# A change to a kernel

A Trainium2 kernel in raw Bass. Each change is traced through the code before it is run; then its result is given, and at the end why.

## The inputs

From the reference program:

~~~python
D_MODEL = 2048
BATCH = 1
SEQ = 256
DEPTH = 1
DEC_BATCH = 8
DEC_SEQ = 4
PAST_LEN = 2048
PAGE_SIZE = 128
N_HEADS = 16
HEAD_DIM = 64
ATTN_WIDTH = N_HEADS * HEAD_DIM
POOL_WIDTH = D_MODEL - ATTN_WIDTH
IN_WIDTH = 3 * ATTN_WIDTH + POOL_WIDTH
POOL_WINDOWS = (2, 4, 8, 16)
N_POOL_GROUPS = len(POOL_WINDOWS)
POOL_GROUP_WIDTH = POOL_WIDTH // N_POOL_GROUPS
POOL_BUF = max(POOL_WINDOWS) - 1
DILATED = ((128, 1), (512, 4), (2048, 16))
MAX_WINDOW = max(w for w, _ in DILATED)
QBLOCK = 128
NUM_BUCKETS = 32
MAX_DISTANCE = MAX_WINDOW
N_GROUPS = 4
EXPERTS_PER_GROUP = 4
N_EXPERTS = N_GROUPS * EXPERTS_PER_GROUP
TOP_K_INNER = 2
D_EXPERT = 512
EPS = 1e-6
SCALE = HEAD_DIM ** -0.5
NEG_INF = -1e30
kernel_name = 'hymba_pool_dilated_hmoe_step'
_drawn_inputs = setup_inputs
def setup_inputs(seed: int = 0) -> dict:
    key = jax.random.key(seed)
    ks = jax.random.split(key, 24)
    win_buf = min(MAX_WINDOW, PAST_LEN)
    nrm = jax.random.normal
    def w(k, shape, fan_in):
        return nrm(k, shape, jnp.float32) * fan_in ** -0.5
    return {
        'x_prompt': nrm(ks[0], (BATCH, SEQ, D_MODEL), jnp.float32),
        'x_sample': nrm(ks[1], (DEC_BATCH, DEC_SEQ, D_MODEL), jnp.float32),
        'cache_k': nrm(ks[2], (DEPTH, DEC_BATCH, win_buf, N_HEADS, HEAD_DIM), jnp.float32),
        'cache_v': nrm(ks[3], (DEPTH, DEC_BATCH, win_buf, N_HEADS, HEAD_DIM), jnp.float32),
        'state_pool': nrm(ks[4], (DEPTH, DEC_BATCH, POOL_BUF, POOL_WIDTH), jnp.float32),
        'rel_bias': 0.5 * nrm(ks[5], (NUM_BUCKETS, N_HEADS), jnp.float32),
        'ln1_w': 1.0 + 0.1 * nrm(ks[6], (DEPTH, D_MODEL), jnp.float32),
        'w_in': w(ks[7], (DEPTH, D_MODEL, IN_WIDTH), D_MODEL),
        'q_norm_w': 1.0 + 0.1 * nrm(ks[8], (DEPTH, HEAD_DIM), jnp.float32),
        'k_norm_w': 1.0 + 0.1 * nrm(ks[9], (DEPTH, HEAD_DIM), jnp.float32),
        'w_pool': w(ks[10], (DEPTH, N_POOL_GROUPS, POOL_GROUP_WIDTH, POOL_GROUP_WIDTH), POOL_GROUP_WIDTH),
        'pool_scale': 1.0 + 0.1 * nrm(ks[11], (DEPTH, POOL_WIDTH), jnp.float32),
        'w_o': w(ks[12], (DEPTH, D_MODEL, D_MODEL), D_MODEL),
        'ln2_w': 1.0 + 0.1 * nrm(ks[13], (DEPTH, D_MODEL), jnp.float32),
        'w_router_group': w(ks[14], (DEPTH, D_MODEL, N_GROUPS), D_MODEL),
        'b_router_group': 0.01 * nrm(ks[15], (DEPTH, N_GROUPS), jnp.float32),
        'w_router_expert': w(ks[16], (DEPTH, D_MODEL, N_EXPERTS), D_MODEL),
        'b_router_expert': 0.01 * nrm(ks[17], (DEPTH, N_EXPERTS), jnp.float32),
        'w_gate': w(ks[18], (DEPTH, N_EXPERTS, D_MODEL, D_EXPERT), D_MODEL),
        'w_up': w(ks[19], (DEPTH, N_EXPERTS, D_MODEL, D_EXPERT), D_MODEL),
        'w_down': w(ks[20], (DEPTH, N_EXPERTS, D_EXPERT, D_MODEL), D_EXPERT),
    }
def setup_inputs(seed=0):
    import zlib
    import numpy as np
    out = dict(_drawn_inputs(seed))
    spreads = {}
    factors = {'q_norm_w': 2.925, 'b_router_group': 64.0, 'b_router_expert': 9.675}
    for name, (base, spread) in spreads.items():
        noise = np.random.default_rng([zlib.crc32(name.encode()), seed]).standard_normal(out[name].shape)
        drawn = base * np.exp(spread * noise) if base else spread * noise
        out[name] = __import__('jax').numpy.asarray(drawn.astype(out[name].dtype))
    for name, factor in factors.items():
        out[name] = (out[name] * factor).astype(out[name].dtype)
    return out
~~~

## The kernel

This version passes the check below. Parts that the changes do not touch are left out, as marked.

~~~python
from contextlib import ExitStack
import math
import numpy as np
import concourse.bass as bass
from concourse import mybir
from concourse.alu_op_type import AluOpType as ALU
F32 = mybir.dt.float32
I32 = mybir.dt.int32
ACT = mybir.ActivationFunctionType
AX = mybir.AxisListType
P = 128
D = 2048
DC = D // P
SEQ, DEC_B, DEC_T, PAST = 256, 8, 4, 2048
NS = DEC_B * DEC_T
TOK = SEQ + NS
CHUNKS = [(0, 128), (128, 128), (256, 32)]
H, HD = 16, 64
PAIRS = H // 2
AW = H * HD
PW = D - AW
IN_W = 3 * AW + PW
TILE = 512
POOL_W = (2, 4, 8, 16)
BUF = 15
GW = PW // 4
NB = 32
EPS = 1e-6
SCALE = HD ** -0.5
NEG = -1e30
FE = 512
NG, EPG = 4, 4
NE = NG * EPG
SLOTS = 6
SLOT = 4096
NEAR = 128
MID = 96
FAR = 96
GV = 5
KEYS = NEAR + MID + FAR + NS
PASSES = 3
def counted(dist):
    d = np.asarray(dist)
    n = ((d <= 128).astype(int) + ((d <= 512) & (d % 4 == 0)) + ((d <= 2048) & (d % 16 == 0)))
    return np.where(d >= 0, n, 0)
def bucket(dist):
    d = np.maximum(np.asarray(dist), 1)
    df = d.astype(np.float32)
    large = 16 + (np.log(df / np.float32(16)) / np.float32(math.log(2048 / 16)) * np.float32(16)).astype(np.int32)
    return np.where(np.asarray(dist) < 16, np.maximum(dist, 0), np.minimum(large, NB - 1))
def log_count(dist):
    n = counted(dist)
    return np.where(n > 0, np.log(np.maximum(n, 1)), NEG).astype(np.float32)
# ... lines 54 to 76 left out
    rows, l = np.arange(SEQ)[:, None], np.arange(SEQ)[None]
# ... lines 78 to 105 left out
class Steps:
    def __init__(self, eng, sem):
        self.eng, self.sem, self.n = eng, sem, 0
        self.turn = None
    def did(self, ins):
        ins.then_inc(self.sem, 1)
        self.n += 1
    def settle(self):
        self.eng.wait_ge(self.sem, self.n if self.turn is None else self.turn + self.n)
    def begin(self, turn, per):
        self.outer, self.per = self.n, per
        self.turn, self.n = turn * per, self.n
    def end(self, turns):
        assert self.n - self.outer == self.per, (self.n - self.outer, self.per)
        self.turn, self.n = None, self.outer + self.per * turns
def hybrid_layer(nc, a, o):
    ctx = ExitStack()
    with ctx:
        build(nc, a, o, ctx)
def build(nc, a, o, ctx):
    def sb(name, shape, dt=F32):
        return ctx.enter_context(nc.sbuf_tensor(name, shape, dt))
    def sem(name):
        return ctx.enter_context(nc.semaphore(name))
    ring = sb("ring", [P, SLOTS, SLOT])
    HT = sb("HT", [P, DC * TOK])
    X = sb("X", [P, 3 * D])
    Z = sb("Z", [P, 3 * IN_W])
    eye2 = sb("eye2", [P, 2 * P])
    small = sb("small", [P, 16 + 16 + 128 + 8 + 16 * 20 + 20 + 64 + 16])
    E = sb("E", [64, KEYS - NS + DEC_B * NS])
    Qbd = sb("Qbd", [P, 520])
    qTs = sb("qTs", [P, PAIRS, NS])
    stage = sb("stage", [P, 6, 256])
    stat = sb("stat", [P, 160])
    pidx = sb("pidx", [P, 40], I32)
    gS = sb("gS", [H, 384])
    gates = sb("gates", [P, 80])
    PS = ctx.enter_context(nc.psum_tensor("PS", [P, 8, TILE], F32))
    hT = HT[:, :].rearrange("p (c t) -> p c t", t=TOK)
    x_rows = X[:, :].rearrange("p (c d) -> p c d", d=D)
# ... lines 147 to 156 left out
    state = X[0:DEC_B * BUF, 2048:3072]
    dT = X[:, 3072:3072 + 4 * TOK].rearrange("p (b c t) -> p b c t", b=2, t=TOK)
    KT = X[:, 0:1280].rearrange("p (a n) -> p a n", n=NEAR + NS)
    SB = X[0:64, 1280:1280 + KEYS]
    PTn, PTw = X[:, 1632:1696], X[0:NS, 1696:1760]
    PTb = [X[0:MID, 1760 + 320 * n:2080 + 320 * n] for n in range(2)]
    SF = [X[0:MID, 2400 + 64 * n:2464 + 64 * n] for n in range(2)]
    OS = X[0:64, 3296:4320]
    PP = X[:, 4320:5088].rearrange("p (b n) -> p b n", b=2)
    PPT = X[:, 5088:5856].rearrange("p (b n) -> p b n", b=2)
    st_q, st_k, st_v = (stage[:, n, :].rearrange("p (c n) -> p c n", c=2) for n in range(3))
    qTz = [stage[:, 3, :], stage[:, 4, :]]
    kTp = stage[:, 5, :]
    zTs = stage[:, :, :].rearrange("p a b -> p (a b)")[:, 0:2 * TOK].rearrange("p (b t) -> p b t", b=2)
    near_k, near_v = z[:, 0, 3 * AW:IN_W], z[:, 1, 3 * AW:IN_W]
    T = ring[:, 4, :].rearrange("p (h n) -> p h n", h=H)
    EC = KEYS - NS + DEC_B * NS
# ... lines 174 to 180 left out
    R = X[:, 5264:5264 + 460]
    LG = X[0:20, 5728:5728 + TOK]
    Pm = Z[:, 2048:3200].rearrange("p (c k n) -> p c k n", c=3, k=3)
    GT = gates[:, 0:70].rearrange("p (n v) -> p n v", v=GV)
    GS = [gates[:, 70 + GV * n:70 + GV * (n + 1)] for n in range(2)]
    HTG = [HT[:, n * 2048:(n + 1) * 2048].rearrange("p (c t) -> p c t", t=P) for n in range(2)]
    XG = [X[:, n * D:(n + 1) * D] for n in range(2)]
    HN = Z[:, 0:2048]
    SIL, HID = Z[:, 3200:3712], Z[:, 3712:4224]
    HIDT = Z[:, 4224:4736].rearrange("p (f t) -> p f t", t=P)
    g_scr = nc.dram_tensor("g_scr", (H, 384), F32).ap()
    q_scr = nc.dram_tensor("q_scr", (NS, AW), F32).ap()
    x1_scr = nc.dram_tensor("x1_scr", (TOK, D), F32).ap()
    landed = [sem(f"landed{s}") for s in range(SLOTS)]
# ... lines 195 to 198 left out
    dve_step, act_step = sem("dve_step"), sem("act_step")
# ... lines 200 to 202 left out
    proj_done, z_moved, zT_moved, zT_turned = (sem(n) for n in ("proj_done", "z_moved", "zT_moved", "zT_turned"))
# ... lines 204 to 209 left out
    mid_done, far_done, sf_turned, pads_ready = sem("mid_done"), sem("far_done"), sem("sf_turned"), sem("pads_ready")
# ... lines 211 to 214 left out
    qbd_ready, p_negmax, p_norm, s_negmax, s_inv, diag = (
        sem(n) for n in ("qbd_ready", "p_negmax", "p_norm", "s_negmax", "s_inv", "diag"))
# ... lines 217 to 232 left out
    def load_columns(sp, w_t, col, par):
        for half in range(2):
            s = 2 * par + half
            sp.dma_start(ring[:, s, :].rearrange("p (c n) -> p c n", n=TILE),
                         w_t[:, half * 8:half * 8 + 8, bass.ds(col, TILE)]).then_inc(landed[s], 16)
    FIRST_BANKS = (7, 0, 1, 2)
    block = ctx.enter_context(nc.Block())
    LOADS_P1, LOADS_AT, LOADS_WO = 4, 8, 2
    BASE_AT, BASE_WO = LOADS_P1, LOADS_P1 + LOADS_AT
    BASE_MOE = [BASE_WO + LOADS_WO] * 4 + [1, 2 + DEC_B]
    @block.sync
    def _(sp):
        sp.dma_start(x_rows[:, 0:2, :], xp_t).then_inc(x_in, 16)
        sp.dma_start(x_rows[0:NS, 2, :], xs_t).then_inc(x_in, 16)
        sp.dma_start(ring[:, 5, 0:384 + 2 * EC], a["c_bias"]).then_inc(landed[5], 16)
        for par in range(2):
            load_columns(sp, w_in_t, par * TILE, par)
        with sp.Fori(1, 4) as i:
            for par in range(2):
                sp.wait_ge(proj_done, 8 * i + (4 * par - 4))
                load_columns(sp, w_in_t, (2 * i + par) * TILE, par)
        sp.wait_ge(bias_moved, 3)
        sp.dma_start(ring[:, 5, 0:1792], a["c_pool"]).then_inc(landed[5], 16)
        sp.dma_start(ring[:, 5, 1792:3840].rearrange("p (g c e) -> p g c e", g=4, c=2),
                     a["w_pool"][0].rearrange("g (c p) e -> p g c e", p=P)).then_inc(state_in, 16)
        sp.wait_ge(h_turned, 12)
        sp.dma_start(state, a["state_pool"][0].rearrange("b r n -> (b r) n")).then_inc(state_in, 16)
        def keys_in(s, i):
            rows = a["cache_k" if s < 2 else "cache_v"][0, bass.ds(i, 1)]
            if s % 2 == 0:
                sp.dma_start(ring[0:MID, s, :], rows[:, PAST - 512:PAST - NEAR].rearrange(
                    "a (p j) h d -> p (a j h d)", j=4)).then_inc(landed[s], 16)
            else:
                sp.dma_start(ring[0:FAR, s, :].rearrange("p (j n) -> p j n", j=4),
                             rows[:, 0:PAST - 512].rearrange("a (p j) h d -> p (a j) (h d)", j=16)[:, 0:4, :]
                             ).then_inc(landed[s], 16)
        def near_rows(name, i):
            return a[name][0, bass.ds(i, 1), PAST - NEAR:PAST].rearrange("a p h d -> p (a h d)")
        def queries_in(i):
            sp.dma_start(ring[0:MID, 5, :].unsqueeze(1), q_scr.rearrange("(b t) n -> b (t n)", t=DEC_T)[
                bass.ds(i, 1), :].unsqueeze(0).to_broadcast([MID, 1, SLOT])).then_inc(landed[5], 16)
        def turn_loads(i, first=False, last=False):
            def free(which, n):
                sp.wait_ge(h_turned, 12)
                sp.wait_ge(which, n)
            if not first:
                free(kt_turned, 2 * i)
            sp.dma_start(near_k, near_rows("cache_k", i)).then_inc(near_in, 16)
            if not first:
                free(near_v_used, i)
            sp.dma_start(near_v, near_rows("cache_v", i)).then_inc(near_v_in, 16)
            if not last:
                free(mid_done, i + 1)
                keys_in(0, i + 1)
            if not first:
                free(used[2], i)
            else:
                free(proj_done, 32)
            keys_in(2, i)
            if not last:
                free(far_done, i + 1)
                queries_in(i + 1)
                sp.wait_ge(h_turned, 12)
                keys_in(1, i + 1)
            if not first:
                free(used[3], i)
            keys_in(3, i)
        sp.wait_ge(proj_done, 28)
        keys_in(0, 0)
        keys_in(1, 0)
        sp.wait_ge(q_stored, 16)
        sp.wait_ge(y_done, 8)
        queries_in(0)
        sp.wait_ge(stored, 16 * 5)
        sp.wait_ge(pstored, 16 * 9)
        turn_loads(0, first=True)
        with sp.Fori(1, DEC_B - 1) as i:
            turn_loads(i)
        turn_loads(DEC_B - 1, last=True)
        for par, frees in enumerate(((mid_done, far_done), (used[2], used[3]))):
            for which in frees:
                sp.wait_ge(which, DEC_B)
            load_columns(sp, w_o_t, par * TILE, par)
        sp.wait_ge(used[3], DEC_B)
        sp.wait_ge(pO, PAIRS + 1)
        sp.wait_ge(stage_ready, 3 * PAIRS)
# ... lines 319 to 323 left out
        for par in range(2):
# ... lines 325 to 328 left out
        def experts(it, par8):
            def up(k):
                wg, wu = (a[n][0, bass.ds(par8 * 8 + k, 1)].rearrange("a (c p) n -> p (a c) n", p=P)
                          for n in ("w_gate", "w_up"))
                for s, w, half, freed, n in ((4, wg, 0, used[4], 1), (5, wg, 1, gate_done, 1),
                                             (0, wu, 0, used[0], 1), (1, wu, 1, up_done, 1)):
                    if s == 0:
                        sp.wait_ge(wo_done, 12)
                    sp.wait_ge(freed, it * 8 + (n + k))
                    sp.dma_start(ring[:, s, :].rearrange("p (c n) -> p c n", n=TILE),
                                 w[:, half * 8:half * 8 + 8, :]).then_inc(landed[s], 16)
            def down(k):
                wd = a["w_down"][0, bass.ds(par8 * 8 + k, 1)].rearrange("a (f p) n -> p (a f) n", p=P)
                sp.wait_ge(wo_done, 16)
                for s, half, freed, n in ((2, 0, used[2], 8), (3, 1, down_done, 1)):
                    sp.wait_ge(freed, it * 8 + (n + k))
                    sp.dma_start(ring[:, s, :].rearrange("p (f n) -> p f n", n=D),
                                 wd[:, half * 2:half * 2 + 2, :]).then_inc(landed[s], 16)
            up(0)
            for k in range(8):
# ... lines 349 to 360 left out
    def _(pool):
        pool.dma_start(o["pool_sample"][0, :, 0:BUF - DEC_T, :], a["state_pool"][0, :, DEC_T:BUF, :]).then_inc(pstored, 16)
        pool.wait_ge(normed, 2)
        pool.dma_start(q_scr, z[0:NS, 2, 0:AW]).then_inc(q_stored, 16)
        pool.wait_ge(normed, 4)
        for n, name in ((1, "k"), (2, "v")):
            if n == 2:
                pool.wait_ge(z_moved, 3 + 18)
            pool.dma_start(o[f"{name}_prompt"][0, 0].rearrange("(c p) h d -> p c (h d)", p=P),
                           z[:, 0:2, n * AW:(n + 1) * AW]).then_inc(stored, 16)
            pool.dma_start(o[f"{name}_sample"][0].rearrange("b t h d -> (b t) (h d)"),
                           z[0:NS, 2, n * AW:(n + 1) * AW]).then_inc(stored, 16)
        pool.wait_ge(z_moved, 3 + 24)
        pool.dma_start(o["pool_prompt"][0, 0], z[P - BUF:P, 1, 3 * AW:IN_W]).then_inc(stored, 16)
        for b in range(DEC_B):
            pool.dma_start(o["pool_sample"][0, b, BUF - DEC_T:BUF, :],
                           z[b * DEC_T:(b + 1) * DEC_T, 2, 3 * AW:IN_W]).then_inc(pstored, 16)
        with pool.Fori(0, PAIRS) as i:
            pool.wait_ge(pT, i + 1)
            for n, dst in ((0, st_q), (1, st_k), (2, st_v)):
                if n == 2:
                    pool.wait_ge(pO, i + 1)
                pool.tensor_copy(dst, z[:, 0:2, bass.ds(i * P + n * AW, P)]).then_inc(stage_ready, 1)
        def stage_rows(col, target, n, nth):
            at = 29 + 2 * n + target
            pool.tensor_copy(pidx[:, at:at + 1], pidx[:, bass.ds(col + 14 * target, 1)]).then_inc(idx_copied, 1)
            pool.wait_ge(idx_copied, nth)
        def gather(n):
            pool.indirect_dma_start(
                out=XG[n], out_offset=None, in_=x1_scr,
                in_offset=bass.IndirectOffsetOnAxis(ap=pidx[:, 29 + 2 * n:30 + 2 * n], axis=0),
            ).then_inc(gathered[n], 16)
        def experts(it):
            for n in range(2):
# ... lines 395 to 399 left out
                pool.indirect_dma_start(
                    out=o["y"], out_offset=bass.IndirectOffsetOnAxis(ap=pidx[:, 30 + 2 * n:31 + 2 * n], axis=0),
                    in_=XG[n], in_offset=None).then_inc(scattered[n], 16)
                stage_rows(it * 2 + (n + 2), 0, n, it * 4 + (2 * n + 4))
                pool.wait_ge(scattered[n], it * 16 + 16)
# ... lines 405 to 444 left out
        def block_out(i, q, done, turn0):
            act.wait_ge(done, 8 * i + (q + 1))
            act.wait_ge(zT_turned, 8 * i + (8 * turn0 + q + 1))
            act.activation(zTs[:, q % 2, :], PS[:, q % 2, 0:TOK], ACT.Copy).then_inc(zT_moved, 1)
        def z_out(i):
            for q in range(8):
                block_out(i, q, proj_done, 0)
                if q in (4, 7):
                    par = q // 7
                    act.wait_ge(zT_turned, 8 * i + (4 * par + 6))
                    for k, (t0, m) in enumerate(CHUNKS):
                        act.activation(z[0:m, k, bass.ds(i * 2 * TILE + par * TILE, TILE)],
                                       PS[0:m, 2 + k, :], ACT.Copy).then_inc(z_moved, 1)
        def head_roots(w):
            for part in range(2):
                act.wait_ge(root_in, 3 + 2 * w + part)
                v = stat[:, 16:48] if part == 0 else stat[0:NS, 48:64]
                act.activation(v, v, ACT.Sqrt).then_inc(roots, 1)
# ... lines 463 to 494 left out
            def prompt_exp(par):
                act.wait_ge(p_negmax, i * 2 + (par + 1))
                for q, (c0, c1) in enumerate(((0, 128), (128, 384))):
                    act.activation(PP[:, par, c0:c1], PS[:, 2 + par, c0:c1], ACT.Exp,
                                   bias=stat[:, 68 + 4 * par + q:69 + 4 * par + q],
                                   accum_out=stat[:, 76 + 4 * par + q:77 + 4 * par + q]).then_inc(p_exp, 1)
            def prompt_turned(par):
                act.wait_ge(pPT, i * 2 + (par + 1))
                act.activation(PPT[:, par, :], PS[:, par, 0:384], ACT.Copy).then_inc(ppt_moved, 1)
            def prompt_scaled(par):
                act.wait_ge(p_inv, i * 2 + (par + 1))
                for q, (c0, c1) in enumerate(((0, 128), (128, 384))):
                    act.activation(PP[:, par, c0:c1], PP[:, par, c0:c1], ACT.Identity,
                                   scale=stat[:, 88 + 2 * par + q:89 + 2 * par + q]).then_inc(p_norm, 1)
# ... lines 509 to 555 left out
            def sil(k):
                act.wait_ge(gate_done, it * 8 + (k + 2))
                act.activation(SIL, PS[:, 0, :], ACT.Silu).then_inc(sil_ready, 1)
            def turned(k):
                act.wait_ge(hidT_done, it * 8 + (k + 1))
                act.activation(HIDT, PS[:, 2, :].rearrange("p (f t) -> p f t", t=P), ACT.Copy).then_inc(hidT_moved, 1)
# ... lines 562 to 577 left out
    def _(pe):
        def mm(out, lhsT, rhs, start, stop):
            return pe.matmul(out, lhsT, rhs, start=start, stop=stop, skip_group_check=True)
        def turn_rows(rows, moved0):
            for n in range(12):
                k, g = n // 4, n % 4
                m = CHUNKS[k][1]
                if n >= 2:
                    pe.wait_ge(h_moved, moved0 + n - 1)
                for q in range(4):
                    c = 4 * g + q
                    ins = pe.transpose(PS[:, 6 + n % 2, q * m:(q + 1) * m], rows[0:m, k, c * P:(c + 1) * P],
                                       eye[0:m, 0:m])
                ins.then_inc(h_turned, 1)
# ... lines 592 to 596 left out
        pe.wait_ge(const_in, 32)
        pe.wait_ge(landed[5], 16)
        mm(PS[0:H, 0, 0:384], relP, c_one, True, True).then_inc(bias_mm, 1)
        for n, (c0, c1) in enumerate(((0, 320), (320, EC))):
# ... lines 601 to 605 left out
        def column_block(i, q, done, moved, base, turn0):
            def turn_block(q):
                pe.wait_ge(zT_moved, 8 * i + (8 * turn0 + q + 3))
                if q % 4 == 0:
                    pe.wait_ge(moved, 6 * i + (3 * (q // 4) + 3))
                for k, (t0, m) in enumerate(CHUNKS):
                    ins = pe.transpose(PS[0:m, 2 + k, (q % 4) * P:(q % 4 + 1) * P], zTs[:, q % 2, t0:t0 + m], eye)
                ins.then_inc(zT_turned, 1)
            pe.wait_ge(zT_moved, 8 * i + (8 * turn0 + q + 1))
            for half in range(2):
                s = 2 * (q // 4) + half
                if q % 4 == 0:
                    pe.wait_ge(landed[s], 16 * i + 16 * (base + 1))
                w = ring[:, s, :].rearrange("p (c n) -> p c n", n=TILE)
                for c in range(8):
                    cc = half * 8 + c
                    ins = mm(PS[:, q % 2, 0:TOK], w[:, c, (q % 4) * P:(q % 4 + 1) * P], hT[:, cc, :],
                             cc == 0, cc == DC - 1)
            ins.then_inc(done, 1)
            if q:
                turn_block(q - 1)
            if q == 7:
                turn_block(7)
        with pe.Fori(0, 4) as i:
            for q in range(8):
                column_block(i, q, proj_done, z_moved, 0, 0)
        pe.wait_ge(normed, 4)
        for w in range(2):
            for pair in range(PAIRS):
                ins = pe.transpose(PS[:, 6, w * 256 + pair * NS:w * 256 + (pair + 1) * NS],
                                   z[0:NS, 2, w * AW + pair * P:w * AW + (pair + 1) * P], eye[0:NS, 0:NS])
        ins.then_inc(sT_done, 1)
        pe.wait_ge(z_moved, 3 + 24)
        pe.wait_ge(landed[5], 32)
        pe.wait_ge(state_in, 32)
        def windows(g):
            for ch in range(2):
                if g >= 2:
                    pe.wait_ge(d_moved, 2 * (g - 2) + ch + 1)
                u0 = 3 * AW + g * GW + ch * P
                bank = PS[:, 2 * (g % 2) + ch, :]
                mm(bank[:, 0:256], z[:, 0, u0:u0 + P], c_pool[:, g * 256:(g + 1) * 256], True, False)
                mm(bank[:, 128:256], z[:, 1, u0:u0 + P], c_pool[:, 1024 + g * 128:1152 + g * 128], False, True)
                mm(bank[:, 256:288], state[:, g * GW + ch * P:g * GW + (ch + 1) * P],
                   c_pool[0:DEC_B * BUF, 1536 + g * 32:1568 + g * 32], False, False)
                mm(bank[:, 256:288], z[0:NS, 2, u0:u0 + P],
                   c_pool[0:NS, 1664 + g * 32:1696 + g * 32], False, True).then_inc(d_done, 1)
        def group_map(g):
            pe.wait_ge(d_moved, 2 * g + 2)
            for eh in range(2):
                if g:
                    pe.wait_ge(y_moved, 2 * (g - 1) + eh + 1)
                for ch in range(2):
                    ins = mm(PS[:, 4 + eh, 0:TOK], wpool[:, g, ch, eh * P:(eh + 1) * P], dT[:, g % 2, ch, :],
                             ch == 0, ch == 1)
                ins.then_inc(y_done, 1)
        windows(0)
        for g in range(4):
            if g < 3:
                windows(g + 1)
            group_map(g)
        pe.wait_ge(landed[4], 16)
        pe.wait_ge(y_moved, 8)
        pe.wait_ge(sT_moved, 2)
        pe.wait_ge(d_moved, 8)
        with pe.Fori(0, PAIRS) as i:
            pe.wait_ge(const_in, 32)
            pe.wait_ge(mid_done, i + 1)
            pe.wait_ge(near_in, i * 16 + 16)
            for pair in range(PAIRS):
# ... lines 676 to 683 left out
            ins.then_inc(pT, 1)
            pe.wait_ge(qbd_ready, i * 2 + 2)
            for pair in range(PAIRS):
                if pair % 4 == 0:
# ... lines 688 to 692 left out
            pe.wait_ge(const_in, 32)
            pe.wait_ge(far_done, i + 1)
            pe.transpose(PS[0:64, 5, MID:MID + FAR], SF[1], eye[0:FAR, 0:FAR]).then_inc(sf_turned, 1)
            pe.wait_ge(qk_moved, i * 3 + 3)
            pe.wait_ge(po_moved, i + 1)
# ... lines 698 to 715 left out
            def outputs(probs, values, start=False, stop=False):
                for vh in range(2):
                    ins = mm(PS[0:64, 6 + vh, :], probs, values[:, vh * TILE:(vh + 1) * TILE], start, stop)
                return ins
            pe.wait_ge(pts_moved, i * 4 + 2)
            outputs(PTw, z[0:NS, 2, 2 * AW:3 * AW], start=True)
            pe.wait_ge(near_v_in, i * 16 + 16)
            outputs(PTn, near_v).then_inc(near_v_used, 1)
            def strided_outputs(n):
                pe.wait_ge(pts_moved, i * 4 + (n + 3))
                pe.wait_ge(landed[2 + n], i * 16 + 16 * (BASE_AT + 1))
                for j in range(4):
                    ins = outputs(PTb[n][:, j * 64:(j + 1) * 64], ring[0:MID, 2 + n, j * AW:(j + 1) * AW],
                                  stop=n == 1 and j == 3)
                ins.then_inc(used[2 + n], 1)
                return ins
            strided_outputs(0)
# ... lines 733 to 750 left out
        pe.wait_ge(po_moved, PAIRS + 1)
        pe.wait_ge(diag, 2 + 2 + 2 * DEC_B)
        def x1_block(c):
            pe.wait_ge(wo_moved, 3 * (c // 4) + 6)
            if c >= 2:
                pe.wait_ge(x1_moved, c - 1)
            for k, (t0, m) in enumerate(CHUNKS):
                ins = pe.transpose(PS[:, 6 + c % 2, t0:t0 + m], z[0:m, k, c * P:(c + 1) * P], eye[0:m, 0:m])
            ins.then_inc(x1_turned, 1)
        def router_block(c):
            pe.wait_ge(x1_moved, c + 1)
            ins = mm(PS[0:20, 5, 0:TOK], wr[:, c, :], x1T[:, c, :], c == 0, c == DC - 1)
            if c == DC - 1:
                ins.then_inc(rl_done, 1)
# ... lines 765 to 783 left out
        def pass_tables(c):
            for what, (sem_in, n_in, col0, n_col) in enumerate(((pm_ready, 3 * c + 3, 160, 8),
                                                                (gates_ready, 1, 232, 20))):
                pe.wait_ge(sem_in, n_in)
                bank = 6 if what == 0 else 5
                for k in range(3):
                    ins = mm(PS[:, bank, 64 + n_col * c:64 + n_col * (c + 1)], Pm[:, c, k, :],
                             R[:, col0 + n_col * k:col0 + n_col * (k + 1)], k == 0, k == 2)
                ins.then_inc(idx_done, 1)
        pass_tables(0)
        def experts(it):
            def up(k, bank, slot0, done):
                for half in range(2):
                    s = slot0 + half
                    pe.wait_ge(landed[s], it * 128 + 16 * (BASE_MOE[s] + k + 1))
                    w = ring[:, s, :].rearrange("p (c n) -> p c n", n=TILE)
                    for c in range(8):
                        cc = half * 8 + c
                        ins = mm(PS[:, bank, :], HTG[k // 4][:, cc, :], w[:, c, :], cc == 0, cc == DC - 1)
                    if half == 0:
                        ins.then_inc(used[s], 1)
                ins.then_inc(done, 1)
            def gate(k):
                if k:
                    pe.wait_ge(sil_ready, it * 8 + k)
                up(k, 0, 4, gate_done)
            def raise_(k):
                if k:
                    pe.wait_ge(hid_ready, it * 8 + k)
                up(k, 1, 0, up_done)
            def turn_hidden(k):
                pe.wait_ge(hid_ready, it * 8 + (k + 1))
                for f in range(4):
                    ins = pe.transpose(PS[:, 2, f * P:(f + 1) * P], HID[:, f * P:(f + 1) * P], eye)
                ins.then_inc(hidT_done, 1)
            def down(k):
# ... lines 820 to 822 left out
                for half in range(2):
                    s = 2 + half
                    pe.wait_ge(landed[s], it * 128 + 16 * (BASE_MOE[s] + k + 1))
                    w = ring[:, s, :].rearrange("p (f n) -> p f n", n=D)
                    for f in range(2):
# ... lines 828 to 834 left out
            def turn_part(j):
                if j % 4 == 0:
                    pe.wait_ge(hn_ready, it * 2 + (j // 4 + 2))
                pe.wait_ge(htg_moved, it * 8 + (j + 4))
                rows_part(7, j % 4)
# ... lines 840 to 854 left out
        def rows_part(bank, r):
            for q in range(4):
                c = 4 * r + q
                ins = pe.transpose(PS[:, bank, q * P:(q + 1) * P], HN[:, c * P:(c + 1) * P], eye)
            ins.then_inc(htg_turned, 1)
# ... lines 860 to 873 left out
    def _(dve):
        steps = Steps(dve, dve_step)
        did, settle = steps.did, steps.settle
# ... lines 877 to 879 left out
        def rms_rows(src, dst, n):
            dve.wait_ge(squares, 3 * n)
            dve.tensor_scalar(stat[:, 4:7], stat[:, 0:3], 1.0 / D, EPS, ALU.mult, ALU.add).then_inc(root_in, 1)
            dve.wait_ge(roots, 1 if n == 1 else 6)
            did(dve.reciprocal(stat[:, 8:11], stat[:, 4:7]))
            settle()
            for k, (t0, m) in enumerate(CHUNKS):
                dve.tensor_scalar(dst[0:m, k, 0:D], src[0:m, k, 0:D], stat[0:m, 8 + k:9 + k], None,
                                  ALU.mult).then_inc(h_rows, 1)
        def columns_out(gain, turned0):
            for n in range(12):
                k, g = n // 4, n % 4
                t0, m = CHUNKS[k]
                dve.wait_ge(h_turned, turned0 + n + 1)
                dve.tensor_tensor(hT[:, 4 * g:4 * g + 4, t0:t0 + m],
                                  PS[:, 6 + n % 2, 0:4 * m].rearrange("p (c t) -> p c t", c=4),
                                  gain[:, 4 * g:4 * g + 4].unsqueeze(2).to_broadcast([P, 4, m]),
                                  ALU.mult).then_inc(h_moved, 1)
# ... lines 898 to 901 left out
        for n, (c0, c1) in enumerate(((0, 320), (320, EC))):
            dve.tensor_tensor(E[:, c0:c1], PS[0:64, 1 + n, 0:c1 - c0], c_mask[:, c0:c1], ALU.add).then_inc(bias_moved, 1)
        dve.memset(Qbd[:, :], 0.0).then_inc(bias_moved, 1)
        columns_out(ln1T, 0)
        for w in range(2):
            dve.wait_ge(z_moved, 9 + 6 * w)
            for part, (m, k0, k1, s0) in enumerate(((P, 0, 2, 16), (NS, 2, 3, 48))):
                nk = k1 - k0
# ... lines 910 to 916 left out
                settle()
                dve.tensor_scalar(sums, sums, 1.0 / HD, EPS, ALU.mult, ALU.add).then_inc(root_in, 1)
                dve.wait_ge(roots, 2 + 2 * w + part)
                did(dve.reciprocal(sums, sums))
                settle()
                did(dve.tensor_tensor(v4, v4, sums.rearrange("p (c h) -> p c h", h=H).unsqueeze(3).to_broadcast(
                    [m, nk, H, HD]), ALU.mult))
                settle()
                dve.tensor_tensor(v4, v4, qkw[0:m, w, :].unsqueeze(1).unsqueeze(1).to_broadcast([m, nk, H, HD]),
                                  ALU.mult).then_inc(normed, 1)
        for g in range(4):
            for ch in range(2):
                dve.wait_ge(d_done, 2 * g + ch + 1)
                if g >= 2:
                    dve.wait_ge(y_done, 2 * (g - 1))
                dve.tensor_copy(dT[:, g % 2, ch, :], PS[:, 2 * (g % 2) + ch, 0:TOK]).then_inc(d_moved, 1)
        for par in range(2):
            other = slice(64 - 64 * par, 128 - 64 * par)
            dve.memset(qTz[par][other], 0.0).then_inc(diag, 1)
        dve.wait_ge(y_done, 8)
        dve.wait_ge(sT_moved, 2)
        for n in range(2):
            dve.memset(PTb[n], 0.0).then_inc(pads_ready, 1)
        def queries_out(i):
            for par in range(2):
                r = slice(64 * par, 64 * par + 64)
                dve.tensor_copy(Qbd[r, :].rearrange("p (a n) -> p a n", n=65)[:, :, 8 * par:8 * par + 49:16],
                                qTs[r, :, bass.ds(i * 4, 4)]).then_inc(qbd_ready, 1)
        def products(n, half):
            v = ring[0:MID, n, half * 2048:(half + 1) * 2048]
            step(dve.tensor_tensor(v, v, ring[0:MID, 5, half * 2048:(half + 1) * 2048], ALU.mult))
        def sums(n, j):
            return dve.tensor_reduce(SF[n][:, 16 * j:16 * j + 16].rearrange("p (a b) -> p b a", a=2),
                                     ring[0:MID, n, j * AW:(j + 1) * AW].rearrange("p (b a d) -> p b a d", a=2, d=HD),
                                     AX.X, ALU.add)
        def step(ins):
            did(ins)
            settle()
        dve.wait_ge(landed[5], 16 * 3)
        queries_out(0)
        for n, done in enumerate((mid_done, far_done)):
            dve.wait_ge(landed[n], 16 * (BASE_AT + 1))
            for half in range(2):
                products(n, half)
                for j in (2 * half, 2 * half + 1):
                    ins = sums(n, j)
            ins.then_inc(done, 1)
        def turn(i, last=False):
            dve.wait_ge(s_done, i + 2)
            dve.tensor_tensor(SB[:, 0:NEAR], PS[0:64, 4, 0:NEAR], E[:, 0:NEAR], ALU.add).then_inc(s_sum, 1)
            dve.tensor_tensor(SB[:, KEYS - NS:KEYS], PS[0:64, 4, NEAR:NEAR + NS],
                              E[:, bass.ds(i * NS + (KEYS - NS), NS)], ALU.add).then_inc(s_sum, 1)
            dve.wait_ge(sf_turned, i + 1)
            dve.scalar_tensor_tensor(SB[:, NEAR:KEYS - NS], PS[0:64, 5, 0:MID + FAR], SCALE, E[:, NEAR:KEYS - NS],
                                     ALU.mult, ALU.add).then_inc(s_sum, 1)
            dve.wait_ge(s_sum, i * 3 + 3)
            step(dve.tensor_reduce(stat[0:64, 64:65], SB, AX.X, ALU.max))
            dve.tensor_scalar(stat[0:64, 65:66], stat[0:64, 64:65], -1.0, None, ALU.mult).then_inc(s_negmax, 1)
            if not last:
                queries_out(i + 1)
            def prompt_max(par):
                dve.wait_ge(pS, i * 2 + (par + 1))
                for q, (c0, c1) in enumerate(((0, 128), (128, 384))):
                    did(dve.tensor_reduce(stat[:, 84 + 2 * par + q:85 + 2 * par + q], PS[:, 2 + par, c0:c1],
                                          AX.X, ALU.max))
                settle()
                dve.tensor_scalar(stat[:, 68 + 4 * par:70 + 4 * par], stat[:, 84 + 2 * par:86 + 2 * par], -1.0, None,
                                  ALU.mult).then_inc(p_negmax, 1)
            prompt_max(0)
            prompt_max(1)
            if not last:
                dve.wait_ge(landed[5], i * 16 + 16 * 4)
                dve.wait_ge(landed[0], i * 16 + 16 * (BASE_AT + 2))
                products(0, 0)
                for j in (0, 1):
                    sums(0, j)
            dve.wait_ge(s_exp, i + 1)
            dve.reciprocal(stat[0:64, 67:68], stat[0:64, 66:67]).then_inc(s_inv, 1)
            for par in range(2):
                dve.wait_ge(p_exp, i * 4 + (2 * par + 2))
                dve.reciprocal(stat[:, 88 + 2 * par:90 + 2 * par], stat[:, 76 + 4 * par:78 + 4 * par]).then_inc(p_inv, 1)
            if not last:
                products(0, 1)
                sums(0, 2)
                sums(0, 3).then_inc(mid_done, 1)
                dve.wait_ge(landed[1], i * 16 + 16 * (BASE_AT + 2))
                for half in range(2):
                    products(1, half)
                    for j in (2 * half, 2 * half + 1):
                        ins = sums(1, j)
                ins.then_inc(far_done, 1)
            dve.wait_ge(sOT, i + 1)
            for par in range(2):
                r = slice(64 * par, 64 * par + 64)
                blocks = PS[r, 3:5, :].rearrange("p a n -> p (a n)")[:, 0:520].rearrange(
                    "p (a n) -> p a n", n=65)[:, :, 8 * par:8 * par + 49:16]
                dve.tensor_copy(hT[r, 0:PAIRS, bass.ds(i * 4 + SEQ, 4)], blocks).then_inc(diag, 1)
        with dve.Fori(0, DEC_B - 1) as i:
            steps.begin(i, 9)
# ... lines 1016 to 1020 left out
        for n in range(DC + 5):
            if n in (4, 8, 12, 16):
                t = n // 4 - 1
                dve.wait_ge(zT_turned, 32 + 4 * t + 6)
                for k, (t0, m) in enumerate(CHUNKS):
                    xt = z[0:m, k, t * TILE:(t + 1) * TILE]
                    dve.tensor_tensor(xt, PS[0:m, 2 + k, :], xt, ALU.add).then_inc(wo_moved, 1)
            if n >= 5:
                c = n - 5
# ... lines 1030 to 1034 left out
        settle()
        dve.tensor_scalar(stat[:, 4:7], stat[:, 0:3], 1.0 / D, EPS, ALU.mult, ALU.add).then_inc(root_in, 1)
        dve.wait_ge(route_in, 16)
        step(dve.memset(R, 0.0))
        dve.wait_ge(roots, 6)
        step(dve.reciprocal(stat[:, 8:11], stat[:, 4:7]))
        def col(c, n=1):
            return R[:, c:c + 3 * n].rearrange("p (k n) -> p k n", n=n)
        dve.wait_ge(lgT_done, 1)
        L = col(0, 20)
# ... lines 1045 to 1055 left out
        def wide(v):
            return v.to_broadcast([P, 3, 4])
        def first_of(dst, src, most):
            step(dve.tensor_tensor(dst, src, wide(most), ALU.is_equal))
            step(dve.tensor_tensor(dst, dst, order, ALU.mult))
            step(dve.tensor_reduce(best, dst, AX.X, ALU.max))
            step(dve.tensor_tensor(dst, dst, wide(best), ALU.is_equal))
        step(dve.tensor_reduce(m1, lg, AX.X, ALU.max))
        first_of(oh, lg, m1)
        dve.tensor_tensor(oh, oh, valid.to_broadcast([P, 3, 4]), ALU.mult).then_inc(oh_ready, 1)
        dve.tensor_tensor(expg, lg, wide(m1), ALU.subtract).then_inc(exp_in, 1)
        rank, pos = col(148, 4), col(220)
# ... lines 1068 to 1075 left out
        def slots(c):
            for k in range(3):
                dve.tensor_scalar(Pm[:, c, k, :], route[:, (2 + c) * P:(3 + c) * P], R[:, 220 + k:221 + k], None,
                                  ALU.is_equal).then_inc(pm_ready, 1)
        def rows_of(c):
            got, miss = R[:, 184 + 8 * c:192 + 8 * c], R[:, 208 + 4 * c:212 + 4 * c]
            step(dve.tensor_copy(got, PS[:, 6, 64 + 8 * c:72 + 8 * c]))
            step(dve.tensor_scalar(miss, got[:, 4:8], -1.0, 1.0, ALU.mult, ALU.add))
            step(dve.tensor_scalar(miss, miss, spare[:, 0:1], None, ALU.mult))
            step(dve.tensor_tensor(miss, miss, got[:, 0:4], ALU.add))
            step(dve.tensor_copy(pidx[:, 14 + 4 * c:18 + 4 * c], miss))
            dve.tensor_copy(pidx[:, 4 * c:4 * c + 4], got[:, 0:4]).then_inc(rows_ready, 1)
# ... lines 1088 to 1119 left out
        def gates_of(c):
            dve.wait_ge(idx_done, 2 * c + 2)
            step(dve.tensor_copy(gates[:, 20 * c:20 * c + 20], PS[:, 5, 64 + 20 * c:84 + 20 * c]))
        gates_of(0)
        dve.sem_inc(out_rows, 4)
        def rows_in(it, n, ahead):
            dve.wait_ge(gathered[n], it * 16 + 16 * (ahead + 1))
            dve.wait_ge(htg_turned, it * 8 + 4 * (n + 2 * ahead))
            scaled_rows(n, it * 2 + (n + 2 * ahead), it * 2 + (n + 2 * ahead + 1))
        def scaled_rows(n, group, nth):
            dve.tensor_copy(GS[n].unsqueeze(1), GT[:, bass.ds(group, 1), :]).then_inc(gs_ready, 1)
            dve.wait_ge(gs_ready, nth)
            dve.tensor_scalar(HN, XG[n], GS[n][:, 4:5], None, ALU.mult).then_inc(hn_ready, 1)
        def quarter_out(n, r, bank):
            dve.tensor_tensor(HTG[n][:, 4 * r:4 * r + 4, :], PS[:, bank, :].rearrange("p (c t) -> p c t", c=4),
                              ln2T[:, 4 * r:4 * r + 4].unsqueeze(2).to_broadcast([P, 4, P]),
                              ALU.mult).then_inc(htg_moved, 1)
# ... lines 1137 to 1149 left out
            def turned_out(j):
                dve.wait_ge(htg_turned, it * 8 + (j + 5))
                quarter_out(1 - j // 4, j % 4, 7)
            def hidden(k):
                dve.wait_ge(sil_ready, it * 8 + (k + 1))
                dve.wait_ge(up_done, it * 8 + (k + 2))
                if k:
                    dve.wait_ge(hidT_done, it * 8 + k)
                dve.scalar_tensor_tensor(HID, SIL, GS[k // 4][:, k % 4:k % 4 + 1], PS[:, 1, :],
                                         ALU.mult, ALU.mult).then_inc(hid_ready, 1)
            def rows_out(n):
                dve.wait_ge(down_done, it * 8 + (4 * n + 5))
                for q in range(4):
                    v = XG[n][:, q * TILE:(q + 1) * TILE]
                    dve.tensor_tensor(v, PS[:, 3 + q, :], v, ALU.add).then_inc(out_rows, 1)
# ... lines 1165 to 1183 left out
_OUTS = [("y", (TOK + P, D)), ("k_prompt", (1, 1, SEQ, H, HD)), ("v_prompt", (1, 1, SEQ, H, HD)),
# ... lines 1185 to 1203 left out
def kernel(**inputs):
# ... lines 1205 to 1213 left out
    for name, v in given.items():
        v = np.ascontiguousarray(v)
        arrays[f"in_{name}"] = v
        a[name] = nc.dram_tensor(f"in_{name}", v.shape, mybir.dt.from_np(v.dtype), kind="ExternalInput").ap()
    for name, shape in _OUTS:
        o[name] = nc.dram_tensor(f"out_{name}", shape, F32, kind="ExternalOutput").ap()
# ... lines 1220 to 1226 left out
~~~

## The check

Each version is built for the chip and then run in the instruction-level simulator with its race detector on. The run must end, and the outputs must be finite and agree with the reference within bounds. A version can fail by a data race, a semaphore race, a deadlock, NaN or inf, wrong values, a read of memory that it has not written, or a refusal by the build. The simulator fills memory that was never written with NaN and refuses most reads of bytes that still belong to an earlier tile. The race detector takes semaphore waits and drains, with what follows from them, as order. Queue order serves between TensorE's matmuls and transposes, except in the row-tile case below; on another engine it does not order a compute instruction's write after an earlier compute instruction's read, whatever the distance. It also counts as data races, when nothing orders them, two engines on one PSUM bank and 32-partition quadrant, reads included; two matmuls from different row tiles of one tiling mode into one bank and quadrant; and two Pool instructions in which different Q7 cores both read or both write the same 16 partitions, the cores being counted from each operand's start partition. A wait on an engine's compute instruction covers its earlier compute instructions. Most reads of SBUF or PSUM bytes last written under another tensor's name are refused, padding included.

## Change 1, to the kernel above

~~~diff
--- before.py
+++ after.py
@@ -137,6 +137,7 @@
     Qbd = sb("Qbd", [P, 520])
     qTs = sb("qTs", [P, PAIRS, NS])
     stage = sb("stage", [P, 6, 256])
+    sf = sb("sf", [MID, 128])
     stat = sb("stat", [P, 160])
     pidx = sb("pidx", [P, 40], I32)
     gS = sb("gS", [H, 384])
@@ -160,7 +161,7 @@
     SB = X[0:64, 1280:1280 + KEYS]
     PTn, PTw = X[:, 1632:1696], X[0:NS, 1696:1760]
     PTb = [X[0:MID, 1760 + 320 * n:2080 + 320 * n] for n in range(2)]
-    SF = [X[0:MID, 2400 + 64 * n:2464 + 64 * n] for n in range(2)]
+    SF = [sf[0:MID, 64 * n:64 * n + 64] for n in range(2)]
     OS = X[0:64, 3296:4320]
     PP = X[:, 4320:5088].rearrange("p (b n) -> p b n", b=2)
     PPT = X[:, 5088:5856].rearrange("p (b n) -> p b n", b=2)
@@ -237,9 +238,9 @@
                          w_t[:, half * 8:half * 8 + 8, bass.ds(col, TILE)]).then_inc(landed[s], 16)
     FIRST_BANKS = (7, 0, 1, 2)
     block = ctx.enter_context(nc.Block())
-    LOADS_P1, LOADS_AT, LOADS_WO = 4, 8, 2
-    BASE_AT, BASE_WO = LOADS_P1, LOADS_P1 + LOADS_AT
-    BASE_MOE = [BASE_WO + LOADS_WO] * 4 + [1, 2 + DEC_B]
+    BASE_AT = [4, 4, 5, 4]
+    BASE_WO = [n + DEC_B for n in BASE_AT]
+    BASE_MOE = [n + 2 for n in BASE_WO] + [1, 2 + DEC_B - 1]
     @block.sync
     def _(sp):
         sp.dma_start(x_rows[:, 0:2, :], xp_t).then_inc(x_in, 16)
@@ -257,20 +258,21 @@
                      a["w_pool"][0].rearrange("g (c p) e -> p g c e", p=P)).then_inc(state_in, 16)
         sp.wait_ge(h_turned, 12)
         sp.dma_start(state, a["state_pool"][0].rearrange("b r n -> (b r) n")).then_inc(state_in, 16)
-        def keys_in(s, i):
+        def keys_in(s, i, slot=None):
+            slot = s if slot is None else slot
             rows = a["cache_k" if s < 2 else "cache_v"][0, bass.ds(i, 1)]
             if s % 2 == 0:
-                sp.dma_start(ring[0:MID, s, :], rows[:, PAST - 512:PAST - NEAR].rearrange(
-                    "a (p j) h d -> p (a j h d)", j=4)).then_inc(landed[s], 16)
+                sp.dma_start(ring[0:MID, slot, :], rows[:, PAST - 512:PAST - NEAR].rearrange(
+                    "a (p j) h d -> p (a j h d)", j=4)).then_inc(landed[slot], 16)
             else:
-                sp.dma_start(ring[0:FAR, s, :].rearrange("p (j n) -> p j n", j=4),
+                sp.dma_start(ring[0:FAR, slot, :].rearrange("p (j n) -> p j n", j=4),
                              rows[:, 0:PAST - 512].rearrange("a (p j) h d -> p (a j) (h d)", j=16)[:, 0:4, :]
-                             ).then_inc(landed[s], 16)
+                             ).then_inc(landed[slot], 16)
         def near_rows(name, i):
             return a[name][0, bass.ds(i, 1), PAST - NEAR:PAST].rearrange("a p h d -> p (a h d)")
-        def queries_in(i):
-            sp.dma_start(ring[0:MID, 5, :].unsqueeze(1), q_scr.rearrange("(b t) n -> b (t n)", t=DEC_T)[
-                bass.ds(i, 1), :].unsqueeze(0).to_broadcast([MID, 1, SLOT])).then_inc(landed[5], 16)
+        def queries_in(i, slot=5):
+            sp.dma_start(ring[0:MID, slot, :].unsqueeze(1), q_scr.rearrange("(b t) n -> b (t n)", t=DEC_T)[
+                bass.ds(i, 1), :].unsqueeze(0).to_broadcast([MID, 1, SLOT])).then_inc(landed[slot], 16)
         def turn_loads(i, first=False, last=False):
             def free(which, n):
                 sp.wait_ge(h_turned, 12)
@@ -287,7 +289,7 @@
             if not first:
                 free(used[2], i)
             else:
-                free(proj_done, 32)
+                free(far_done, 1)
             keys_in(2, i)
             if not last:
                 free(far_done, i + 1)
@@ -296,13 +298,15 @@
                 keys_in(1, i + 1)
             if not first:
                 free(used[3], i)
-            keys_in(3, i)
+                keys_in(3, i)
         sp.wait_ge(proj_done, 28)
         keys_in(0, 0)
-        keys_in(1, 0)
         sp.wait_ge(q_stored, 16)
+        queries_in(0, slot=1)
+        sp.wait_ge(proj_done, 32)
+        keys_in(1, 0, slot=2)
+        keys_in(3, 0)
         sp.wait_ge(y_done, 8)
-        queries_in(0)
         sp.wait_ge(stored, 16 * 5)
         sp.wait_ge(pstored, 16 * 9)
         turn_loads(0, first=True)
@@ -615,7 +619,7 @@
             for half in range(2):
                 s = 2 * (q // 4) + half
                 if q % 4 == 0:
-                    pe.wait_ge(landed[s], 16 * i + 16 * (base + 1))
+                    pe.wait_ge(landed[s], 16 * i + 16 * (base[s] + 1))
                 w = ring[:, s, :].rearrange("p (c n) -> p c n", n=TILE)
                 for c in range(8):
                     cc = half * 8 + c
@@ -628,7 +632,7 @@
                 turn_block(7)
         with pe.Fori(0, 4) as i:
             for q in range(8):
-                column_block(i, q, proj_done, z_moved, 0, 0)
+                column_block(i, q, proj_done, z_moved, [0] * 4, 0)
         pe.wait_ge(normed, 4)
         for w in range(2):
             for pair in range(PAIRS):
@@ -723,7 +727,7 @@
             outputs(PTn, near_v).then_inc(near_v_used, 1)
             def strided_outputs(n):
                 pe.wait_ge(pts_moved, i * 4 + (n + 3))
-                pe.wait_ge(landed[2 + n], i * 16 + 16 * (BASE_AT + 1))
+                pe.wait_ge(landed[2 + n], i * 16 + 16 * (BASE_AT[2 + n] + 1))
                 for j in range(4):
                     ins = outputs(PTb[n][:, j * 64:(j + 1) * 64], ring[0:MID, 2 + n, j * AW:(j + 1) * AW],
                                   stop=n == 1 and j == 3)
@@ -924,6 +928,31 @@
                 settle()
                 dve.tensor_tensor(v4, v4, qkw[0:m, w, :].unsqueeze(1).unsqueeze(1).to_broadcast([m, nk, H, HD]),
                                   ALU.mult).then_inc(normed, 1)
+        def queries_out(i):
+            for par in range(2):
+                r = slice(64 * par, 64 * par + 64)
+                dve.tensor_copy(Qbd[r, :].rearrange("p (a n) -> p a n", n=65)[:, :, 8 * par:8 * par + 49:16],
+                                qTs[r, :, bass.ds(i * 4, 4)]).then_inc(qbd_ready, 1)
+        def products(slot, half, q_slot=5):
+            v = ring[0:MID, slot, half * 2048:(half + 1) * 2048]
+            step(dve.tensor_tensor(v, v, ring[0:MID, q_slot, half * 2048:(half + 1) * 2048], ALU.mult))
+        def sums(n, j, slot=None):
+            slot = n if slot is None else slot
+            return dve.tensor_reduce(SF[n][:, 16 * j:16 * j + 16].rearrange("p (a b) -> p b a", a=2),
+                                     ring[0:MID, slot, j * AW:(j + 1) * AW].rearrange("p (b a d) -> p b a d", a=2, d=HD),
+                                     AX.X, ALU.add)
+        def step(ins):
+            did(ins)
+            settle()
+        def first_scores(n, slot):
+            dve.wait_ge(landed[slot], 16 * (BASE_AT[0] + 1))
+            for half in range(2):
+                products(slot, half, q_slot=1)
+                for j in (2 * half, 2 * half + 1):
+                    ins = sums(n, j, slot)
+            ins.then_inc((mid_done, far_done)[n], 1)
+        dve.wait_ge(landed[1], 16 * (BASE_AT[1] + 1))
+        first_scores(0, 0)
         for g in range(4):
             for ch in range(2):
                 dve.wait_ge(d_done, 2 * g + ch + 1)
@@ -937,30 +966,8 @@
         dve.wait_ge(sT_moved, 2)
         for n in range(2):
             dve.memset(PTb[n], 0.0).then_inc(pads_ready, 1)
-        def queries_out(i):
-            for par in range(2):
-                r = slice(64 * par, 64 * par + 64)
-                dve.tensor_copy(Qbd[r, :].rearrange("p (a n) -> p a n", n=65)[:, :, 8 * par:8 * par + 49:16],
-                                qTs[r, :, bass.ds(i * 4, 4)]).then_inc(qbd_ready, 1)
-        def products(n, half):
-            v = ring[0:MID, n, half * 2048:(half + 1) * 2048]
-            step(dve.tensor_tensor(v, v, ring[0:MID, 5, half * 2048:(half + 1) * 2048], ALU.mult))
-        def sums(n, j):
-            return dve.tensor_reduce(SF[n][:, 16 * j:16 * j + 16].rearrange("p (a b) -> p b a", a=2),
-                                     ring[0:MID, n, j * AW:(j + 1) * AW].rearrange("p (b a d) -> p b a d", a=2, d=HD),
-                                     AX.X, ALU.add)
-        def step(ins):
-            did(ins)
-            settle()
-        dve.wait_ge(landed[5], 16 * 3)
+        first_scores(1, 2)
         queries_out(0)
-        for n, done in enumerate((mid_done, far_done)):
-            dve.wait_ge(landed[n], 16 * (BASE_AT + 1))
-            for half in range(2):
-                products(n, half)
-                for j in (2 * half, 2 * half + 1):
-                    ins = sums(n, j)
-            ins.then_inc(done, 1)
         def turn(i, last=False):
             dve.wait_ge(s_done, i + 2)
             dve.tensor_tensor(SB[:, 0:NEAR], PS[0:64, 4, 0:NEAR], E[:, 0:NEAR], ALU.add).then_inc(s_sum, 1)
@@ -985,8 +992,8 @@
             prompt_max(0)
             prompt_max(1)
             if not last:
-                dve.wait_ge(landed[5], i * 16 + 16 * 4)
-                dve.wait_ge(landed[0], i * 16 + 16 * (BASE_AT + 2))
+                dve.wait_ge(landed[5], i * 16 + 16 * 3)
+                dve.wait_ge(landed[0], i * 16 + 16 * (BASE_AT[0] + 2))
                 products(0, 0)
                 for j in (0, 1):
                     sums(0, j)
@@ -999,7 +1006,7 @@
                 products(0, 1)
                 sums(0, 2)
                 sums(0, 3).then_inc(mid_done, 1)
-                dve.wait_ge(landed[1], i * 16 + 16 * (BASE_AT + 2))
+                dve.wait_ge(landed[1], i * 16 + 16 * (BASE_AT[1] + 2))
                 for half in range(2):
                     products(1, half)
                     for j in (2 * half, 2 * half + 1):
~~~

### Trace

**1. Hunks in order.**
- `sf = sb("sf", [MID, 128])`: a new SBUF tensor; `SF` moves to it from `X[0:MID, 2400:2528]`.
- `BASE_AT` and `BASE_WO` become lists per slot, and `BASE_MOE` is recomputed.
- `keys_in` and `queries_in` take a slot; data and `landed[slot]` follow it.
- `turn_loads`: for the first turn, `keys_in(2, 0)` waits `far_done` 1, and `keys_in(3, 0)` is skipped.
- SP prologue: queries 0 to slot 1, far keys 0 to slot 2, far values 0 to slot 3, all before `y_done`.
- PE: `base[s]` in `column_block`, `BASE_AT[2 + n]` in `strided_outputs`.
- DVE: helpers move up; `first_scores(0, 0)` runs before the pool copies, `first_scores(1, 2)` after the `PTb` memsets, then `queries_out(0)`. The wait in `turn` on `landed[5]` is renumbered; those on `[0]`, `[1]` now index `BASE_AT` and keep their numbers.

**2. Space, in bytes per partition.** ring 98304, HT 18432, X 24576, Z 49152, eye2 1024, small 588·4 = 2352, E 576·4 = 2304, Qbd 2080, qTs 1024, stage 6144, sf 512, stat 640, pidx 160, gS 1536, gates 320. The sum is 208560. The Trainium skill's SBUF page gives about 208 KiB usable. The printed tensors leave about 4,300, and the growth is 512.

**3. Are the loads of each slot counted correctly?**
- Slot 0: 4 projection loads, keys 0 as the 5th, keys 1..7 as 6th to 12th. `first_scores(0, 0)` waits 16·5 = 80. `turn` waits 16i + 96: 96 at i=0, 144 at i=3, 192 at i=6. All match.
- Slot 1: 4, then queries 0 as the 5th (DVE waits 80), then far keys 1..7 as 6th to 12th; `turn` waits 96 + 16i. Match.
- Slot 2: 4, then far keys 0 as the 5th, then values 0..7 as 6th to 13th. `first_scores(1, 2)` waits 16·(`BASE_AT[0]`+1) = 80, which uses another slot's constant but the right number. PE waits 16i + 16·6: 96 first, 208 at i=7.
- Slot 3: 4, then 8 value loads; PE waits 80 to 192.
- Slot 5: `c_bias` 16, `c_pool` 32, queries 1 at 48; DVE waits 16i + 48, the last 144 at i=6 for queries 7.

**4. Later phases.** `BASE_WO` is [12, 12, 13, 12], and the w_o load is the next on each slot. `BASE_MOE` is [14, 14, 15, 14, 1, 9]; slot 5 has 2 + 7 = 9 earlier loads. The w_o call of `column_block` is on a line left out; the indexing `base[s]` fits a list handed over by that name. Counts agree with the loads.

**5. Do slots get overwritten while read?** `proj_done` 28 is trip i=3, q=3, the last use of slots 0 and 1; SP waits it before `keys_in(0, 0)` and the queries into slot 1. `proj_done` 32 is awaited before slots 2 and 3. For queries 0, slot 1 is read until the second `first_scores`; `keys_in(1, 1)` follows `free(far_done, i + 1)`, 1. Slot 2 is refilled by `keys_in(2, 0)` after `free(far_done, 1)`, slot 0 after `free(mid_done, 1)`. These increments sit on the last `sums`, and a wait covers earlier DVE work. Slot 5 is refilled only after `y_done` 8, when the PE has read `c_pool` and `wpool`.

**6. Two DMAs in flight on one semaphore?** The skill's DMA page warns that early increments of a second DMA can fill the first's count. Slot 1's 6th load follows `far_done`, behind DVE's wait for 80. Slot 2's 6th does as well. Slot 3's 6th follows `free(used[3], 1)`, incremented after PE's wait for 80. Slot 0's 6th follows `mid_done` 1. In trips i≥1 the `used` and `done` waits do the same. No wait can be met by the wrong load.

**7. Are the query bytes written?** `pool.wait_ge(normed, 2)` precedes the `q_scr` DMA; SP waits `q_stored` 16 before reading it. The broadcast fills rows 0..95 of slot 1 over all 4096 columns, exactly what `products` reads. Both key loads fill rows 0..95 too.

**8. Can the earlier DVE wait deadlock?** DVE waits `landed[1]` 80 after its last `normed`. SP needs only `bias_moved` 3, `h_turned`, `proj_done` 28 and `q_stored`, all reachable from DVE work already issued. For `landed[2]` it needs `proj_done` 32, which depends on PE and ACT projection moves, not on the pool copies. The `y_done` that DVE awaits before `PTb` follows from its own `d_moved` increments; SP's waits on `y_done`, `stored` and `pstored` come after all prologue loads. `keys_in(2, 0)` needs `far_done` 1, which needs nothing after it on SP. No cycle closes.

**9. SF's new place.** `sums` j=0..3 write columns 16j..16j+15 of 64, on 96 partitions, so both halves of `sf` are full before `mid_done` and `far_done`. PE transposes `SF[1]` after `far_done` with `eye[0:FAR, 0:FAR]`. The `SF[0]` transpose is among lines left out after `pe.wait_ge(mid_done, i + 1)`. In `turn`, DVE rewrites `SF` after `sf_turned` and `s_done` waits at its head, as `sums(0, j)` come later. Moving out of `X` also removes any clash with `state` (columns 2048..3071), still read by the windows when `first_scores(0, 0)` writes.

**10. What did `mid_done` formerly carry?** It came after the `qTz` and `PTb` memsets and `queries_out(0)`; now it precedes them. Could PE read `qTz` unzeroed? In trip 0 PE waits `far_done` 1 before `qk_moved` and the following left-out block; `far_done` is incremented after those memsets. `Qbd` has its own `pe.wait_ge(qbd_ready, i * 2 + 2)`. PSUM reuse by PE rests on `y_moved` 8, `sT_moved` 2 and `d_moved` 8, awaited before the loop.

**11. Qbd's earlier ordering.** The zero memset increments `bias_moved`; `queries_out(0)` no longer follows a `landed[5]` wait. SP waits `bias_moved` 3 before every prologue load, and DVE's `landed[1]` wait inherits it. `dve.wait_ge(sT_moved, 2)` still precedes the reads of `qTs`.

**12. DVE read after write.** The skill's VectorE page says the DRAIN does not make such a read safe. Each `products` goes through `step`, so `settle()` waits `dve_step`. The same four `did` calls remain before `steps.begin(i, 9)`, only earlier, and the loop body's nine are unchanged. Both inputs of the product start at partition 0.

**13. Weighing.** No fault is established. The riskiest new access is far keys 0 in slot 2 with queries 0 in slot 1, both later reused; `free(far_done, 1)` before `keys_in(2, i)` and `free(far_done, i + 1)` before `keys_in(1, i + 1)` close it. The remainder of the doubt lies in consumers of `mid_done` on lines left out. The forecast is a pass.

Verdict before the run: it passes the check (chance of passing: 87 in 100).

### Result

The version passed the check.

## Why change 1 passed

A near version failed with a data race:

~~~text
RaceCondition: Single-core race (core 0)
READ(X) without proper synchronization with prior op WRITE(X) which is DVE instruction #48, but this READ is only synchronized with DVE instructions through #46.
Prior Instruction I-3889 : DVE TensorReduce wait:S[dve_step]>=18 out=[dt.float32@X_set+2400:[[6144, 96], [1, 8], [8, 2]]] in=[dt.float32@ring_set:[[24576, 96], [64, 16], [1, 64]]] op=AluOpType.add axis=AxisListType.X 
[cut]
~~~

From that version to this one:

~~~diff
--- before.py
+++ after.py
@@ -138,4 +138,5 @@
     qTs = sb("qTs", [P, PAIRS, NS])
     stage = sb("stage", [P, 6, 256])
+    sf = sb("sf", [MID, 128])
     stat = sb("stat", [P, 160])
     pidx = sb("pidx", [P, 40], I32)
@@ -161,5 +162,5 @@
     PTn, PTw = X[:, 1632:1696], X[0:NS, 1696:1760]
     PTb = [X[0:MID, 1760 + 320 * n:2080 + 320 * n] for n in range(2)]
-    SF = [X[0:MID, 2400 + 64 * n:2464 + 64 * n] for n in range(2)]
+    SF = [sf[0:MID, 64 * n:64 * n + 64] for n in range(2)]
     OS = X[0:64, 3296:4320]
     PP = X[:, 4320:5088].rearrange("p (b n) -> p b n", b=2)
~~~

The easiest place to break is moving `first_scores(0, 0)` ahead of the pooling copies, because `SF` shared bytes with `state`. `state = X[0:DEC_B * BUF, 2048:3072]` occupies partitions 0 to 119. The old `SF[0]` was columns 2400 to 2463 on partitions 0 to 95, inside it.

Through `state`, `windows(1)` reads columns 2304 to 2559 of `X`, and neither `windows(0)` nor `windows(1)` waits for `d_moved`. In the kernel before the change the score sums followed `dve.wait_ge(y_done, 8)`, which comes after every window matmul. The early scores lose that wait.

The line that keeps it right is `SF = [sf[0:MID, 64 * n:64 * n + 64] for n in range(2)]`.

The near version lacks only `sf` and this line. Its message names a DVE `TensorReduce` writing `X_set+2400` on 96 partitions. That matches `sums(0, 0)` from the early `first_scores`. The reader is cut off; it is likely a `windows` matmul reading `state`, ordered only through DVE instruction #46.

The deciding rule comes from the check's text: only waits and drains, with what follows from them, order two engines. The architecture page agrees that unsynchronised access to one memory is a real hazard. Overwriting `state` before its read would also give wrong pool sums (not run).

On a chip. No chip run of this version is shown, and a pass in the simulator leaves that open.

The trace in hindsight. Step 9 decided it: it sees that leaving `X` frees `state` columns 2048 to 3071, "still read by the windows when `first_scores(0, 0)` writes". It does not work out the overlap at 2400, and step 13 ranks the ring slots as riskier, so the true cause takes only one clause.



The recount agrees: 208560 bytes, first waits of 80, later waits of 96 to 192 and 208, and `BASE_MOE` of [14, 14, 15, 14, 1, 9].

Step 4 leaned on the unprinted w_o call. Steps 9 and 10 leaned on the unprinted `SF[0]` transpose and its neighbours. The pass settles these doubts for the simulator only.

To carry over. When work that writes a scratch view of a shared buffer is moved ahead of a wait, list the other views of those columns and check whether their readers on another engine were ordered only by that wait.
